# Two-layer modulated trunk: gated linear recurrence, top-k sparse attention, squared-ReLU feed-forward

A Trainium2 kernel in Tile, and a series of changes to it. Each change is traced through the code, then its result is given.

The activations are kept transposed, as eight tiles of 128 channels by 512 tokens for each half `h`. Matmul operands are split into a float32r high part and a remainder, and `mm3` adds three products into one PSUM tile. Layer 0 runs a gated recurrence through `plan` in `mixer0` and then the FFN; layer 1 scores keys with an indexer, masks all but the top 256 and runs attention, with an FFN after it. Side work is threaded between the main steps: `self.fill` is popped by `pump`, `turns` by `turn_next`, and a generator in `self.bg` is advanced by `mix`. Tile places every semaphore from the order in which the code writes and reads each tile, and gives out slots per tag: 54 for `a`, five each for `wh` and `wl`, four for `ps`, two for `pd`.

## The inputs

The reference program's inputs, by name, type and shape:

~~~text
x: float32 [1, 1024, 1024]
c: float32 [1, 1024]
norm_mix_g: float32 [2, 1024]
norm_ffn_g: float32 [2, 1024]
ada_w: float32 [2, 1024, 6144]
ada_b: float32 [2, 6144]
a_w_in: float32 [1, 1024, 2560]
a_conv_w: float32 [1, 4, 1280]
a_conv_b: float32 [1, 1280]
a_gate_r_w: float32 [1, 5, 256, 256]
a_gate_r_b: float32 [1, 1280]
a_gate_i_w: float32 [1, 5, 256, 256]
a_gate_i_b: float32 [1, 1280]
a_lambda: float32 [1, 1280]
a_w_out: float32 [1, 1280, 1024]
b_w_in: float32 [1, 1024, 1736]
b_q_norm_g: float32 [1, 64]
b_k_norm_g: float32 [1, 64]
b_w_out: float32 [1, 1024, 1024]
ffn_w1: float32 [2, 1024, 4096]
ffn_w2: float32 [2, 4096, 1024]
~~~

## The kernel

This version passes the check below. Parts that the changes do not touch are left out, as marked.

~~~python
from contextlib import ExitStack
import numpy as np
import concourse.bass as bass
import concourse.tile as tile
from concourse import mybir
from concourse.masks import make_identity
FT = mybir.dt.float32
FR = mybir.dt.float32r
BF = mybir.dt.bfloat16
I32 = mybir.dt.int32
AF = mybir.ActivationFunctionType
OP = mybir.AluOpType
AX = mybir.AxisListType
S = 1024
D = 1024
KT = 8
HT = 512
P = 128
FF = 4096
DR = 1280
NBLK = 5
EPS = 1e-6
NEG = -1e30
FLAG = -3e38
DEAD = -1e38
TOPK = 256
GELU_C = 0.7978845608028654
ROPE_INV = [
# ... lines 29 to 36 left out
INS = ["x", "c", "norm_mix_g", "norm_ffn_g", "ada_w", "ada_b", "a_w_in", "a_conv_w", "a_conv_b",
       "a_gate_r_w", "a_gate_r_b", "a_gate_i_w", "a_gate_i_b", "a_lambda", "a_w_out", "b_w_in",
       "b_q_norm_g", "b_k_norm_g", "b_w_out", "ffn_w1", "ffn_w2"]
class Norm:
    def __init__(self, T, h):
        self.T, self.h = T, h
    def sq(self, kt):
        T, nc = self.T, self.T.nc
        x = T.x[self.h, kt]
        if kt == 0:
            self.acc = T.nlong()
            nc.scalar.activation(self.acc, x, AF.Square)
        else:
            sq = T.nshort()
            nc.scalar.activation(sq, x, AF.Square)
            nc.vector.tensor_tensor(self.acc, self.acc, sq, op=OP.add)
    def sq_all(self):
        for kt in range(KT):
            self.sq(kt)
    def stat(self, sums=None):
        T, nc = self.T, self.T.nc
        if sums is None:
            sums = T.ps()[:, 0:4]
            for c in range(4):
                nc.tensor.matmul(sums[:, c:c + 1], self.acc[:, c * P:(c + 1) * P], T.ones[:, 0:1],
                                 start=True, stop=True)
        r = T.small([P, 4], "rs")
        nc.vector.tensor_scalar(r, sums, 1.0 / D, EPS, op0=OP.mult, op1=OP.add)
        r2 = T.small([P, 4], "rs")
        nc.gpsimd.tensor_tensor(r2, r, T.mhalf[:, 0:4], op=OP.pow)
        self.dg = T.nlong()
        for c in range(4):
            nc.vector.tensor_scalar(self.dg[:, c * P:(c + 1) * P], T.ident, r2[:, c:c + 1], None, op0=OP.mult)
    def bc(self, keep=None):
        T, nc = self.T, self.T.nc
        ps = T.ps() if keep is None else T.pd()[:, 0]
        nc.tensor.matmul(ps, T.ones, self.dg, start=True, stop=True)
        if keep is not None:
            self.rstd = keep
            nc.scalar.copy(self.rstd, ps)
        else:
            self.rstd = ps
    def apply1(self, kt, A, sh, first=False):
        T, nc = self.T, self.T.nc
        t = T.nshort()
        hh, hl = T.tileR(), T.tileR()
        a, b = A[:, kt:kt + 1], sh[:, kt:kt + 1]
        if first:
            nc.gpsimd.tensor_tensor(t, T.x[self.h, kt], self.rstd, op=OP.mult)
            nc.scalar.activation(hh, t, AF.Identity, bias=b, scale=a)
            nc.scalar.activation(t, t, AF.Identity, bias=b, scale=a)
            nc.vector.tensor_tensor(hl, t, hh.bitcast(FT), op=OP.subtract)
        else:
            nc.vector.tensor_tensor(t, T.x[self.h, kt], self.rstd, op=OP.mult)
            nc.vector.tensor_scalar(t, t, a, b, op0=OP.mult, op1=OP.add)
            nc.scalar.copy(hh, t)
            nc.gpsimd.tensor_tensor(hl, t, hh.bitcast(FT), op=OP.subtract)
        return hh, hl
    def apply(self, A, sh):
        return [self.apply1(kt, A, sh) for kt in range(KT)]
class FFN:
    NP = FF // 256
    def __init__(self, T, l, g2, hx, tail):
        self.T, self.l, self.g2, self.hx, self.tail = T, l, g2, hx, tail
        self.W1, self.W2, self.H = {}, {}, {}
    def load1(self, p):
        T, w1 = self.T, self.T.i["ffn_w1"]
        self.W1[p] = [T.weights(w1[self.l, q * 512:(q + 1) * 512, p * 256:(p + 1) * 256]
                                .rearrange("(k p) c -> p k c", p=P), [4, 256]) for q in range(2)]
    def load2(self, p, c):
        T, w2 = self.T, self.T.i["ffn_w2"]
        self.W2[p, c] = T.weights(w2[self.l, 2 * p * P:(2 * p + 2) * P, c * 512:(c + 1) * 512]
                                  .rearrange("(j p) c -> p j c", p=P), [2, 512])
    def f1(self, p, h, square="dve", mid={}):
        T, nc = self.T, self.T.nc
        pd = T.pd()
        for kt in range(KT):
            if kt in mid:
                mid[kt]()
            wh, wl = self.W1[p][kt // 4]
            for j in range(2):
                s = slice(j * P, (j + 1) * P)
                T.mm3(pd[:, j], (wh[:, kt % 4, s], wl[:, kt % 4, s]), self.hx[h][kt], kt == 0, kt == KT - 1)
        for j in range(2):
            r = T.tmp("r")
            nc.scalar.activation(r, pd[:, j], AF.Relu)
            if square == "dve":
                nc.vector.tensor_tensor(r, r, r, op=OP.mult)
            else:
                nc.scalar.activation(r, r, AF.Square)
            qh, ql = T.hidR(), T.hidR()
            nc.scalar.copy(qh, r)
            nc.any.tensor_tensor(ql, r, qh.bitcast(FT), op=OP.subtract)
            self.H[p, h, j] = (qh, ql)
            T.pump()
    def f2(self, ps_, h, m0=0, m1=KT, load=False):
        T, nc = self.T, self.T.nc
        kk = [(p, j) for p in ps_ for j in range(2)]
        for m in range(m0, m1):
            if load and m % 4 == 0:
                for p in ps_:
                    self.load2(p, m // 4)
            ps = T.ps()
            s = slice(m % 4 * P, (m % 4 + 1) * P)
            for k, (p, j) in enumerate(kk):
                wh, wl = self.W2[p, m // 4]
                T.mm3(ps, (wh[:, j, s], wl[:, j, s]), self.H[p, h, j], k == 0, k == len(kk) - 1)
            xt = T.x[h, m]
            nc.vector.scalar_tensor_tensor(xt, ps, self.g2[:, m:m + 1], xt, op0=OP.mult, op1=OP.add)
            if ps_[-1] == self.NP - 1:
                self.tail(h, m)
            T.pump()
    def single(self, h, p0=0, mid={}, done=0):
        NP = self.NP
        for p in range(p0, min(p0 + 4, NP)):
            if p >= p0 + done:
                self.load1(p)
                self.f1(p, h, "act", mid)
        for p in range(p0, NP, 2):
            self.f2([p, p + 1], h, load=True)
            for q in (p + 4, p + 5):
                if q < NP:
                    self.load1(q)
                    self.f1(q, h, "act", mid)
class Trunk:
    def __init__(self, ctx, tc, ins, out):
        self.ctx, self.tc, self.nc = ctx, tc, tc.nc
        self.i, self.out = ins, out
        nc = self.nc
        self.const = ctx.enter_context(tc.tile_pool(name="const", bufs=1))
        self.wp = ctx.enter_context(tc.tile_pool(name="wp", bufs=5))
        self.smp = ctx.enter_context(tc.tile_pool(name="smp", bufs=6))
        self.np = ctx.enter_context(tc.tile_pool(name="np", bufs=3))
        self.act = ctx.enter_context(tc.tile_pool(name="act", bufs=54))
        self.psum = ctx.enter_context(tc.tile_pool(name="psum", bufs=8, space=bass.MemoryType.PSUM))
        self.dram = ctx.enter_context(tc.tile_pool(name="dram", bufs=1, space=bass.MemoryType.DRAM))
        self.tp = None
        self.n = 0
        self.x, self.xd = {}, {}
        self.fill = []
        self.fillpe = []
        self.bg, self.rate, self.due = None, 1, 0
        self.lo = [1]
        self.ada_late = []
        self.ident = self.const.tile([P, P], FT, name="ident")
        make_identity(nc, self.ident)
        self.identR = self.const.tile([P, P], FR, name="identR")
        nc.vector.tensor_copy(self.identR, self.ident)
        self.ones = self.const.tile([P, P], FT, name="ones")
        nc.vector.memset(self.ones, 1.0)
        self.mhalf = self.const.tile([P, 32], FT, name="mhalf")
        nc.vector.memset(self.mhalf, -0.5)
    def nm(self, s):
        self.n += 1
        return f"{s}{self.n}"
    def ps(self):
        return self.psum.tile([P, 512], FT, name=self.nm("ps"), tag="ps", bufs=4)
    def pd(self):
        return self.psum.tile([P, 2, 512], FT, name=self.nm("pd"), tag="pd", bufs=2)
    def tile(self):
        return self.act.tile([P, HT], FT, name=self.nm("a"), tag="a")
    def tileR(self):
        return self.act.tile([P, HT], FR, name=self.nm("a"), tag="a")
    def tmp(self, s="t"):
        return self.tp.tile([P, HT], FT, name=self.nm(s), tag="t")
    def tmpR(self, s="t"):
        return self.tp.tile([P, HT], FR, name=self.nm(s), tag="t")
    def nlong(self):
        return self.np.tile([P, HT], FT, name=self.nm("nl"), tag="nl", bufs=4)
    def nshort(self):
        return self.np.tile([P, HT], FT, name=self.nm("ns"), tag="ns")
    def hidR(self):
        return self.tmpR("hid") if self.layer == 0 or self.hidpool else self.tileR()
    def small(self, shape, tag):
        return self.smp.tile(shape, FT, name=self.nm(tag), tag=tag)
    def pepump(self, n=1):
        for _ in range(n):
            if self.fillpe:
                self.fillpe.pop(0)()
    def mix(self, w=1):
        self.due += w * self.rate
        while self.due >= 1 and self.bg is not None:
            self.due -= 1
            if next(self.bg, self) is self:
                self.bg = None
    def finish(self):
        for _ in self.bg or ():
            pass
        self.bg = None
    def pump(self, n=1):
        for _ in range(n):
            if self.fill:
                self.fill.pop(0)()
    def drain(self):
        while self.fill:
            self.fill.pop(0)()
    def weights(self, srcs, shape):
        nc = self.nc
        raw = self.wp.tile([P] + shape, FT, name=self.nm("raw"), tag="raw", bufs=3)
        if not isinstance(srcs, list):
            srcs = [(Ellipsis, srcs)]
        for idx, src in srcs:
            nc.sync.dma_start(raw if idx is Ellipsis else raw[idx], src)
        wh = self.wp.tile([P] + shape, FR, name=self.nm("wh"), tag="wh")
        wl = self.wp.tile([P] + shape, FR, name=self.nm("wl"), tag="wl")
        nc.scalar.copy(wh, raw)
        self.lo.append(self.lo.pop(0))
        eng = nc.gpsimd if self.lo[-1] else nc.vector
        eng.tensor_tensor(wl, raw, wh.bitcast(FT), op=OP.subtract)
        return wh, wl
    def mm3(self, out, w, x, start, stop):
        pe = self.nc.tensor
        (wh, wl), (xh, xl) = w, x
        pe.matmul(out, wh, xh, start=start, stop=False)
        pe.matmul(out, wh, xl, start=False, stop=False)
        pe.matmul(out, wl, xh, start=False, stop=stop)
    def params(self):
        nc, i = self.nc, self.i
        self.col = self.const.tile([P, 224], FT, name="col")
# ... lines 256 to 277 left out
        self.cond = self.const.tile([P, 8], FT, name="cond")
        nc.vector.scalar_tensor_tensor(self.cond, th, 1.0, col[:, 0:8], op0=OP.add, op1=OP.mult)
        nc.vector.tensor_scalar(self.cond, self.cond, 0.5, None, op0=OP.mult)
    def lru_params(self):
        nc, col = self.nc, self.col
        hb = self.const.tile([P, 20], FT, name="hb")
# ... lines 284 to 303 left out
        sp = self.const.tile([P, 20], FT, name="sp")
# ... lines 305 to 310 left out
    def ada_fill(self, chunks):
        todo = []
        for c in chunks:
            macs, fin = self.ada(*c)
            todo += macs[:3] + self.ada_late + macs[3:]
            self.ada_late = [fin]
        self.fill += todo + [lambda: None] * 3 + self.ada_late
        self.ada_late = []
    def ada(self, l, j, gain=None):
        nc = self.nc
        m = self.const.tile([P, KT], FT, name=f"mod{l}{j}")
        self.mod[l, j] = m
        st = {}
        def mac(k):
            if k == 0:
                st["acc"] = [self.tile(), self.tile()]
            s = self.cond[:, k:k + 1]
            for c in range(2):
                r = self.tile()
                o = j * D + c * 512
                nc.scalar.dma_start(r, self.i["ada_w"][l, k * P:(k + 1) * P, o:o + 512])
                a = st["acc"][c]
                if k == 0:
                    nc.vector.tensor_scalar(a, r, s, None, op0=OP.mult)
                else:
                    nc.vector.scalar_tensor_tensor(a, r, s, a, op0=OP.mult, op1=OP.add)
        def fin():
            t = self.small([P, KT], "adat")
            for c in range(2):
                ps = self.ps()
                for b in range(4):
                    nc.tensor.transpose(ps[:, b * P:(b + 1) * P], st["acc"][c][:, b * P:(b + 1) * P], self.ident)
                nc.vector.tensor_reduce(t[:, c * 4:c * 4 + 4], ps.rearrange("p (b k) -> p b k", b=4),
                                        axis=AX.X, op=OP.add)
            if gain is None:
                nc.vector.tensor_tensor(m, t, self.ada_b(l, j), op=OP.add)
            else:
                t2 = self.small([P, KT], "adat")
                nc.vector.tensor_tensor(t2, t, self.ada_b(l, j), op=OP.add)
                nc.vector.scalar_tensor_tensor(m, t2, 1.0, gain, op0=OP.add, op1=OP.mult)
        return [lambda k=k: mac(k) for k in range(KT)], fin
    def load_x(self, h, pool):
        tk = {}
        for t in range(4):
            r = (h * 4 + t) * P
            tk[t] = pool.tile([P, D], FT, name=self.nm("st"), tag="st")
            self.nc.sync.dma_start(tk[t], self.i["x"][0, r:r + P])
        return lambda t, kt: tk[t] if kt is None else tk[t][:, kt * P:(kt + 1) * P]
    def turn_x(self, h, tk):
        nc = self.nc
        for kt in range(KT):
            ps = self.ps()
            for t in range(4):
                nc.tensor.transpose(ps[:, t * P:(t + 1) * P], tk(t, kt), self.ident)
            self.x[h, kt] = self.tile()
            nc.vector.tensor_copy(self.x[h, kt], ps)
    def startup(self, pool, norm, normb):
        nc, V, A = self.nc, self.nc.vector, self.nc.scalar
        A0 = self.mod[0, 1] = self.const.tile([P, KT], FT, name="mod01")
        S0 = self.mod[0, 0] = self.const.tile([P, KT], FT, name="mod00")
        def raw():
            return pool.tile([P, D], FT, name=self.nm("st"), tag="st")
# ... lines 373 to 383 left out
        wt, ad = {}, {}
        def load(kt):
            c0 = kt * P
            a = []
# ... lines 388 to 400 left out
        def mac(kt):
            s = pool.tile([P, 2 * P], FT, name=self.nm("ma"), tag="ma", bufs=2)
# ... lines 403 to 426 left out
        for kt in range(KT):
            h.append(norm.apply1(kt, A0, S0, first=True))
            wh = self.wp.tile([P, 768], FR, name=self.nm("wh"), tag="wh")
            wl = self.wp.tile([P, 768], FR, name=self.nm("wl"), tag="wl")
# ... lines 431 to 446 left out
    def mixer0(self, hx, g1, tail, first, plan):
# ... lines 448 to 450 left out
        halo = self.const.tile([P, 10, 3], FT, name="halo")
        last = self.const.tile([P, 10], FT, name="hlast")
        def wcols(c0):
            return [self.weights(w_in[0, q * 512:(q + 1) * 512, c0:c0 + 256].rearrange("(k p) c -> p k c", p=P),
                                 [4, 256]) for q in range(2)]
# ... lines 456 to 495 left out
        def lru(u, h):
# ... lines 497 to 521 left out
            for m in range(2):
# ... lines 523 to 525 left out
                hs = self.tmp("hs")
                V.tensor_tensor_scan(hs, a, b, 0.0 if h == 0 else last[:, f:f + 1], op0=OP.mult, op1=OP.add)
                if h == 0:
                    V.tensor_copy(last[:, f:f + 1], hs[:, HT - 1:HT])
                V.scalar_tensor_tensor(hs, hs, 0.5, gt[u, m], op0=OP.mult, op1=OP.mult)
                yh, yl = self.tileR(), self.tileR()
                A.copy(yh, hs)
                G.tensor_tensor(yl, hs, yh.bitcast(FT), op=OP.subtract)
                Y[u, h, m] = (yh, yl)
        def oproj(u, h):
            W = [self.weights(w_out[0, (2 * u + j) * P:(2 * u + j + 1) * P, :], [D]) for j in range(2)]
            for m in range(KT):
                ps = self.ps()
                s = slice(m * P, (m + 1) * P)
# ... lines 540 to 548 left out
        conv(1, 0, first[2])
        for k, step in enumerate(plan):
            if callable(step):
                step()
            else:
                {"c": conv, "g": gate, "l": lru, "o": oproj}[step[0]](int(step[1]), int(step[2]))
            self.pump(2 if k < 3 else 1)
    def l1_consts(self):
        nc, pool = self.nc, self.l1p
        self.K = [[self.tileR()] for k in range(4)]
        self.Vt = pool.tile([P, 8, P], FR, name="Vt")
        self.wi = pool.tile([P, 8, 8], FT, name="wi")
        self.qtab = [pool.tile([P, 8, 64], FT, name=f"qtab{k}") for k in range(2)]
        cm = pool.tile([P, 256], BF, name="cm")
        nc.gpsimd.memset(cm, 0.0)
        nc.gpsimd.affine_select(cm[:, 128:256], cm[:, 128:256], pattern=[[-1, P]], base=0, channel_multiplier=1,
                                compare_op=OP.is_ge, fill=NEG)
        self.mask = {0: cm[:, 128:256], 1: cm}
        self.rstd_b = pool.tile([P, HT], FT, name="rstd_b")
        self.ktab = {}
        gq = pool.tile([P, 64], FT, name="gq")
        gk = pool.tile([P, 64], FT, name="gk")
        for g, n in ((gq, "b_q_norm_g"), (gk, "b_k_norm_g")):
            src = self.i[n]
            nc.scalar.dma_start(g, bass.AP(tensor=src.tensor, offset=src.offset, ap=[[0, P], [1, 64]]))
        nc.vector.tensor_scalar(gq, gq, 0.125, None, op0=OP.mult)
        def load_base():
            base = [self.tile(), self.tile()]
            for b, n in zip(base, ("rope_c", "rope_s")):
                nc.scalar.dma_start(b.rearrange("p (t d) -> p t d", d=64),
                                    self.i[n].rearrange("(t p) d -> p t d", p=P))
            return base
        def fold(dst, b, g, k, t0, n):
            bv = b.rearrange("p (t d) -> p t d", d=64)[:, t0:t0 + n]
            if k == 0:
                gb = g.rearrange("p (o d) -> p o d", o=1).to_broadcast([P, n, 64])
                nc.vector.tensor_tensor(dst, bv, gb, op=OP.mult)
            else:
                for e in range(2):
                    gb = g[:, 32 - 32 * e:64 - 32 * e].rearrange("p (o d) -> p o d", o=1).to_broadcast([P, n, 32])
                    s = slice(32 * e, 32 * e + 32)
                    nc.vector.tensor_tensor(dst[:, :, s], bv[:, :, s], gb, op=OP.mult)
        def ktabs(h, base):
            for k in range(2):
                t = self.tile()
                tv = t.rearrange("p (t e d) -> p t e d", t=4, e=2)
                fold(tv[:, :, 0], base[k], gk, k, 4 * h, 4)
                nc.gpsimd.tensor_copy(tv[:, :, 1], base[k].rearrange("p (t d) -> p t d", d=64)[:, 4 * h:4 * h + 4])
                self.ktab[k, h] = tv
        def second_half():
            for k in self.K:
                k.append(self.tileR())
            ktabs(1, load_base())
        self.second_half = second_half
        base = load_base()
        for k in range(2):
            fold(self.qtab[k], base[k], gq, k, 0, 8)
        ktabs(0, base)
    def rope(self, x, C, Sn, n):
        V = self.nc.vector
        s = self.tile()[:, 0:n * 64].rearrange("p (n d) -> p n d", d=64)
        V.tensor_tensor(s[:, :, 0:32], x[:, :, 32:64], Sn[:, :, 0:32], op=OP.mult)
        V.tensor_tensor(s[:, :, 32:64], x[:, :, 0:32], Sn[:, :, 32:64], op=OP.mult)
        V.tensor_tensor(x, x, C, op=OP.mult)
        V.tensor_tensor(x, x, s, op=OP.add)
        return x
    def proj_tok(self, hx, t, W, n):
        ps = self.ps()
        s = slice((t % 4) * P, (t % 4 + 1) * P)
        pe = self.nc.tensor
        for kt in range(KT):
            hh, hl = hx[kt]
            wh, wl = W[kt // 2]
            a, b = wh[:, kt % 2, 0:n], wl[:, kt % 2, 0:n]
            pe.matmul(ps[:, 0:n], hh[:, s], a, start=kt == 0, stop=False)
            pe.matmul(ps[:, 0:n], hh[:, s], b, start=False, stop=False)
            pe.matmul(ps[:, 0:n], hl[:, s], a, start=False, stop=kt == KT - 1)
            yield
        return ps
    def b_cols(self, pieces):
        n = sum(b - a for a, b in pieces)
        W = []
# ... lines 631 to 633 left out
                src = self.i["b_w_in"][0, q * 256:(q + 1) * 256, a:b].rearrange("(k p) c -> p k c", p=P)
                srcs.append(((slice(None), slice(None), slice(o, o + b - a)), src))
                o += b - a
            W.append(self.weights(srcs, [2, n]))
        return W, n
    def rstd_cols(self, ss, n, div):
        V = self.nc.vector
        r, y, t = (self.small([P, n], "rq") for _ in range(3))
        V.tensor_scalar(r, ss, 1.0 / div, EPS, op0=OP.mult, op1=OP.add)
        yi = y.bitcast(I32)
        V.tensor_scalar(yi, r.bitcast(I32), 1, None, op0=OP.arith_shift_right)
        V.tensor_scalar(yi, yi, -1, 0x5F3759DF, op0=OP.mult, op1=OP.add)
        for _ in range(3):
            V.scalar_tensor_tensor(t, y, -0.5, y, op0=OP.mult, op1=OP.mult)
            V.tensor_tensor(t, t, r, op=OP.mult)
            V.scalar_tensor_tensor(y, t, 1.5, y, op0=OP.add, op1=OP.mult)
        return y
    def split_heads(self, r, nh, parity):
        nc = self.nc
        out = []
        for g in range(nh // 4):
            rv = r.rearrange("p (i e) d -> p e i d", e=2)[:, g] if parity else r[:, 4 * g:4 * g + 4]
            z = self.tileR()
            zv = z.rearrange("p (i e) -> p i e", i=4)
            nc.scalar.copy(zv[:, :, 0:64], rv)
            nc.gpsimd.tensor_tensor(zv[:, :, 64:128], rv, zv[:, :, 0:64].bitcast(FT), op=OP.subtract)
            out.append(z)
        return out
    def turn4(self, z, dst):
# ... lines 663 to 666 left out
        if isinstance(dst, list):
            for b in range(4):
                nc.scalar.copy(dst[b], ps[:, b * P:(b + 1) * P])
        else:
            nc.scalar.copy(dst, ps)
    def kv_steps(self, h, hx):
        nc, V, A, G = self.nc, self.nc.vector, self.nc.scalar, self.nc.gpsimd
        W = []
        def step(t):
            if not W:
                W.extend(self.b_cols([(1024, 1280), (1664, 1736)]))
            ps = yield from self.proj_tok(hx, t, *W)
            A.copy(self.Vt[:, t, 0:64], ps[:, 64:128])
            V.tensor_tensor(self.Vt[:, t, 64:128], ps[:, 64:128], self.Vt[:, t, 0:64].bitcast(FT), op=OP.subtract)
            V.tensor_scalar(self.wi[:, t], ps[:, 320:328], 8.0 ** -0.5 * 0.125, None, op0=OP.mult)
            if t >= 2:
                self.qi[t] = self.tile()
                A.copy(self.qi[t][:, 0:128], ps[:, 128:256])
            kk = self.smp.tile([P, 2, 64], FT, name=self.nm("kk"), tag="kk", bufs=2)
            ss = self.small([P, 1], "ss")
            A.activation(kk[:, 0], ps[:, 0:64], AF.Square, accum_out=ss)
            rs = self.rstd_cols(ss, 1, 64)
            A.copy(kk[:, 1], ps[:, 256:320])
            A.activation(kk[:, 0], ps[:, 0:64], AF.Identity, scale=rs)
            r = self.rope(kk, self.ktab[0, h][:, t % 4], self.ktab[1, h][:, t % 4], 2)
            z = self.tileR()
            zv = z.rearrange("p (l e u d) -> p l e u d", l=2, e=2, u=2)
            for u in range(2):
                A.copy(zv[:, 0, :, u], r)
                G.tensor_tensor(zv[:, 1, :, u], r, zv[:, 0, :, u].bitcast(FT), op=OP.subtract)
            dst = [k[t // 4][:, (t % 4) * P:(t % 4 + 1) * P] for k in self.K]
            return [lambda: self.turn4(z, dst)]
        return [lambda t=t: step(t) for t in range(4 * h, 4 * h + 4)]
    def qi_steps(self, h, hx):
        A = self.nc.scalar
        W = []
        def step(t):
            if not W:
                W.extend(self.b_cols([(1280, 1664)]))
            ps = yield from self.proj_tok(hx, t, *W)
            A.copy(self.qi[t][:, 128:512], ps[:, 0:384])
            Ci = self.ktab[0, h][:, t % 4, 1:2].to_broadcast([P, 8, 64])
            Si = self.ktab[1, h][:, t % 4, 1:2].to_broadcast([P, 8, 64])
            r = self.rope(self.qi[t].rearrange("p (n d) -> p n d", d=64), Ci, Si, 8)
            zs = self.split_heads(r, 8, False)
            self.qiT[t] = [self.tileR(), self.tileR()]
            return [lambda z=z, d=d: self.turn4(z, d) for z, d in zip(zs, self.qiT[t])]
        return [lambda t=t: step(t) for t in range(max(2, 4 * h), 4 * h + 4)]
    def q_group(self, h, g, hx):
        nc, V, A, pe = self.nc, self.nc.vector, self.nc.scalar, self.nc.tensor
        W, _ = self.b_cols([(512 * g, 512 * g + 512)])
# ... lines 718 to 735 left out
        for t in range(4):
            T = 4 * h + t
# ... lines 738 to 745 left out
            def turn(p, T=T, zs=zs):
                self.turn4(zs[p], self.qT[T, g, p])
                self.turned.add((T, g, p))
            out.append([lambda p=p, turn=turn: turn(p) for p in range(2)])
        return out
    def idx_steps(self, t):
        nc, V, A = self.nc, self.nc.vector, self.nc.scalar
        L = (t + 1) * P
        def step(hd):
            if hd == 0:
                self.sc[t] = self.scp.tile([P, L], FT, name=f"sc{t}")
            sc = self.sc[t]
            q = self.qiT[t][hd // 4][:, (hd % 4) * P:(hd % 4 + 1) * P]
            ps = self.ps2(L)
            for c0 in range(0, L, 512):
                n = min(512, L - c0)
                nc.tensor.matmul(ps[:, c0:c0 + n], q, self.K[1][c0 // 512][:, 0:n], start=True, stop=False)
                nc.tensor.matmul(ps[:, c0:c0 + n], q, self.K[3][c0 // 512][:, 0:n], start=False, stop=True)
            w = self.wi[:, t, hd:hd + 1]
            if hd == 0:
                V.tensor_scalar(sc, ps[:, 0:L], 0.0, w, op0=OP.max, op1=OP.mult)
            else:
                for c0 in range(0, L, 512):
                    n = min(512, L - c0)
                    r = self.tmp("ir")
                    A.activation(r[:, 0:n], ps[:, c0:c0 + n], AF.Relu)
                    V.scalar_tensor_tensor(sc[:, c0:c0 + n], r[:, 0:n], w, sc[:, c0:c0 + n], op0=OP.mult, op1=OP.add)
            if hd == 7:
                nc.gpsimd.affine_select(sc[:, t * P:L], sc[:, t * P:L], pattern=[[-1, P]], base=0,
                                        channel_multiplier=1, compare_op=OP.is_ge, fill=DEAD)
        return [lambda hd=hd: step(hd) for hd in range(8)]
    def ps2(self, L):
        return self.ps() if L <= 512 else self.pd().rearrange("p a b -> p (a b)")
    def topk_steps(self, t):
        nc, V = self.nc, self.nc.vector
        sc = self.sc[t]
        L = (t + 1) * P
        self.mask[t] = sc
        def step():
            m8 = self.small([P, 8], "m8")
            V.max(m8, sc)
            V.match_replace(sc, m8, sc, FLAG)
        def fin():
            V.tensor_scalar(sc, sc, 2 * DEAD, NEG, op0=OP.is_gt, op1=OP.mult)
        return [step] * (TOPK // 8) + [fin]
    def attention(self, h, before=None):
        nc, V, A, G, pe = self.nc, self.nc.vector, self.nc.scalar, self.nc.gpsimd, self.nc.tensor
        units = [(t, g, p) for g in range(2) for t in range(4 * h, 4 * h + 4) for p in range(2)]
        O = {}
# ... lines 795 to 800 left out
        def qk(u, i0):
            t, g, p = u
            L = (t + 1) * P
# ... lines 804 to 811 left out
            for e in range(step):
# ... lines 813 to 819 left out
                if wide:
                    s = self.wp.tile([P, S], FT, name=self.nm("s"), tag=("wh", "wl")[i % 2])
# ... lines 822 to 839 left out
        def turn(u, kt):
            ps = self.ps()
            for i in range(4):
                pe.transpose(ps[:, i * P:(i + 1) * P], st[u, i][:, kt * P:(kt + 1) * P], self.ident)
            ph, pl = self.np.tile([P, HT], FR, name=self.nm("nl"), tag="nl", bufs=4), self.tmpR("pl")
            A.copy(ph, ps)
            V.tensor_tensor(pl, ps, ph.bitcast(FT), op=OP.subtract)
            st[u, "p", kt] = (ph, pl)
        def pv(u, kt):
# ... lines 849 to 857 left out
            if p == 0:
                O[t, g] = self.tile()
# ... lines 860 to 869 left out
        def cost(u):
            return 4 if wide or u[0] >= 2 else u[0] + 1
        done, live, self.units = 0, 0.0, 0
        pvq = []
        for k, u in enumerate(units):
            nk = u[0] + 1
            for kt in range(nk):
                want = 4 * k + 4 * kt / nk + 6 if wide else len(heads) * step
                while done * step < want and done < len(heads) and live + cost(heads[done][0]) * step / 4 <= slots:
                    live += cost(heads[done][0]) * step / 4
                    qk(*heads[done])
                    done += 1
                    self.mix(step / 2)
                turn(u, kt)
                self.mix()
                pvq.append((u, kt))
                if len(pvq) > 2:
                    pv(*pvq.pop(0))
                    self.mix()
            live -= cost(u)
            self.units = k + 1
            self.pump()
        while pvq:
            pv(*pvq.pop(0))
    def out_weights(self, g, ch):
        return [self.weights(self.i["b_w_out"][0, q * 256:(q + 1) * 256, ch * 512:(ch + 1) * 512]
                             .rearrange("(k p) c -> p k c", p=P), [2, 512]) for q in (2 * g, 2 * g + 1)]
    def proj_out(self, h, g1, g, tail=None):
        for ch in range(2):
            W = self.out_weights(g, ch)
            for mi in range(4):
                m = 4 * ch + mi
                ps = self.ps()
                s = slice(mi * P, (mi + 1) * P)
                for k in range(4):
                    wh, wl = W[k // 2]
                    self.mm3(ps, (wh[:, k % 2, s], wl[:, k % 2, s]), self.OT[4 * g + k], k == 0, k == 3)
                    yield
                xt = self.x[h, m]
                self.nc.vector.scalar_tensor_tensor(xt, ps, g1[:, m:m + 1], xt, op0=OP.mult, op1=OP.add)
                if tail:
                    tail(h, m)
    def spill(self, h, m):
        if (h, m) not in self.xd:
            self.xd[h, m] = self.dram.tile([P, HT], FT, name=f"xd{h}{m}")
        self.nc.sync.dma_start(self.xd[h, m], self.x[h, m])
    def reload(self, h):
        for m in range(KT):
            self.x[h, m] = self.tile()
            self.nc.sync.dma_start(self.x[h, m], self.xd[h, m])
    def store(self, h):
        nc = self.nc
        for t in range(4):
            for c in range(2):
                ps = self.ps()
                for b in range(4):
                    nc.tensor.transpose(ps[:, b * P:(b + 1) * P], self.x[h, 4 * c + b][:, t * P:(t + 1) * P],
                                        self.ident)
                o = self.tmp("o")
                (nc.scalar.copy if (t + c) % 2 else nc.vector.tensor_copy)(o, ps)
                r = h * 4 + t
                (nc.scalar if h == 0 else nc.sync).dma_start(
                    self.out[0, r * P:(r + 1) * P, c * 512:(c + 1) * 512], o)
    def run(self):
        tc = self.tc
        mod = self.mod = {}
        N = {}
        hm, hf = {}, {}
        def pool(st, name, bufs):
            return st.enter_context(tc.tile_pool(name=name, bufs=bufs))
        def sqs(key):
            def tail(h, m):
                if m == 0:
                    N[key, h] = Norm(self, h)
                N[key, h].sq(m)
            return tail
        def none(h, m):
            pass
        turns = []
        def steps(fs, lag=2):
            run(feed(fs, lag))
        def run(gen):
            for _ in gen:
                pass
        def feed_q(h, g, hx):
            turns.extend((yield from self.q_group(h, g, hx)))
        def feed(fs, lag=2):
            for f in fs:
                turns.append((yield from f()))
                while len(turns) > lag:
                    turn_next()
                yield
        def turn_next():
            for g in turns.pop(0):
                g()
        def flush():
            while turns:
                turn_next()
        self.turn_next, self.turned = turn_next, set()
        NJ = 8
        sq1 = sqs("m1")
        def tail(h, m):
            sq1(h, m)
            self.spill(h, m)
        self.layer = 0
        N["m0", 0], N["m0", 1] = Norm(self, 0), Norm(self, 1)
        with ExitStack() as st:
            hm[0], first = self.startup(pool(st, "start", 9), N["m0", 0], N["m0", 1])
        F = FFN(self, 0, None, hf, None)
        with ExitStack() as st:
            self.tp = pool(st, "tmp0", 19)
            self.lru_params()
            macs, fin = self.ada(0, 2)
            self.fill += macs + [fin]
            self.ada_fill([(0, 4, self.gffn(0)), (0, 3), (0, 5)])
            self.pump(4)
            def nB():
                N["m0", 1].bc()
                hm[1] = N["m0", 1].apply(mod[0, 1], mod[0, 0])
            def nA():
                N["f0", 0].bc()
                hf[0] = N["f0", 0].apply(mod[0, 4], mod[0, 3])
            def f1(p):
                self.drain()
                F.load1(p)
                F.f1(p, 0)
            def f1b():
                def bcB():
                    N["f0", 1].bc()
                    hf[1] = N["f0", 1].apply(mod[0, 4], mod[0, 3])
                F.load1(1)
                F.f1(1, 0, mid={4: lambda: N["f0", 1].stat(), 6: bcB})
            plan = ["g10", "l00", "l10", "c20", "o00", "g20", "o10", "l20",
                    "c30", "g30", "o20", "l30", nB, "c40", "g40", "o30", "l40",
                    "c01", "g01", "o40", "l01", "c11", "g11", "o01", "l11", "c21", "g21", "o11", "l21",
                    lambda: N["f0", 0].stat(), "c31", "g31", "c41", "o21", "l31", "g41", "l41", nA, "o31",
                    lambda: f1(0), "o41", f1b]
            self.mixer0(hm, lambda: mod[0, 2], sqs("f0"), first, plan)
            self.drain()
            F.g2, F.tail = mod[0, 5], tail
            self.ada_fill([(1, 1, self.gmix(1)), (1, 0), (1, 2), (1, 4, self.gffn(1)), (1, 3), (1, 5)])
            F.load2(0, 0), F.load2(0, 1)
            F.f1(0, 1), F.f1(1, 1)
            for p in range(NJ):
                if p:
                    F.load2(p, 0), F.load2(p, 1)
                for h in range(2):
                    F.f2([p], h)
                if p + 2 < NJ:
                    F.load1(p + 2)
                    F.f1(p + 2, 0), F.f1(p + 2, 1)
            self.drain()
            F.single(0, NJ)
        self.layer = 1
        l1 = self.ctx.enter_context(ExitStack())
        self.l1p = pool(l1, "l1", 1)
        self.scp = self.l1p
        with ExitStack() as st:
            self.tp = pool(st, "tmpt", 12)
            self.hidpool = self.tp
            self.qi, self.qiT, self.qT, self.sc = {}, {}, {}, {}
            hm[0] = []
            def start():
                N["m1", 0].bc()
                hm[0] += N["m1", 0].apply(mod[1, 1], mod[1, 0])
                self.l1_consts()
            def idx(t):
                flush()
                for f in self.idx_steps(t):
                    f()
                self.fill += self.topk_steps(t)
            N["m1", 0].stat()
            F.load1(NJ)
            F.f1(NJ, 1)
            start()
            blocks = [lambda: steps(self.kv_steps(0, hm[0]), 4),
                      lambda: (flush(), steps(self.qi_steps(0, hm[0]), 4)),
                      lambda: idx(2), lambda: idx(3), lambda: None,
                      lambda: (flush(), run(feed_q(0, 0, hm[0])))]
            for p in range(NJ, F.NP):
                if p + 1 < F.NP:
                    F.load1(p + 1)
                    F.f1(p + 1, 1)
                F.load2(p, 0), F.load2(p, 1)
                F.f2([p], 1)
                if blocks:
                    blocks.pop(0)()
            self.hidpool = None
            self.lo = [1, 0]
            N["m1", 1].stat()
            for k, _ in enumerate(feed_q(0, 1, hm[0])):
                if k == 3:
                    N["m1", 1].bc(keep=self.rstd_b)
                    hm[1] = N["m1", 1].apply(mod[1, 1], mod[1, 0])
                    self.second_half()
            self.drain()
            def background():
                yield from feed(self.kv_steps(1, hm[1]), 2)
                yield from feed(self.qi_steps(1, hm[1]), 2)
                flush()
                self.reload(0)
                while self.units < 8 + 1:
                    yield
                yield from self.proj_out(0, mod[1, 2], 0)
            self.bg, self.rate = background(), 1
            self.attention(0)
            self.finish()
            flush()
        with ExitStack() as st:
            self.scp = pool(st, "sc", 1)
            self.tp = pool(st, "tmp1", 5)
            self.lo = [0]
            run(self.proj_out(0, mod[1, 2], 1, sqs("f1")))
            N["f1", 0].stat()
            idx(4), idx(5)
            N["f1", 0].bc()
            hf[0] = N["f1", 0].apply(mod[1, 4], mod[1, 3])
            idx(6), idx(7)
            def tail1(h, m):
                if m == 0:
                    self.reload(1)
                if m == 3:
                    hm[2] = N["m1", 1].apply(mod[1, 1], mod[1, 0])
            self.lo = [1]
            FFN(self, 1, mod[1, 5], hf, tail1).single(0)
            self.lo = [1, 0]
            run(feed_q(1, 0, hm[2]))
            run(feed_q(1, 1, hm[2]))
            self.lo = [1]
            self.store(0)
            flush()
            def before(u):
                t = u[0]
                while len(self.fill) > 33 * (7 - t):
                    self.pump()
            self.attention(1, before)
            self.reload(1)
            run(self.proj_out(1, mod[1, 2], 0))
            run(self.proj_out(1, mod[1, 2], 1, sqs("f1")))
            N["f1", 1].stat()
            N["f1", 1].bc()
            hf[1] = N["f1", 1].apply(mod[1, 4], mod[1, 3])
            FFN(self, 1, mod[1, 5], hf, none).single(1)
            self.store(1)
def _rope_tables():
    ang = np.arange(S, dtype=np.float32)[:, None] * np.asarray(ROPE_INV, dtype=np.float32)[None, :]
    c, s = np.cos(ang.astype(np.float64)), np.sin(ang.astype(np.float64))
    return (np.concatenate([c, c], axis=1).astype(np.float32),
            np.concatenate([-s, s], axis=1).astype(np.float32))
def build(nc, aps, out):
    with tile.TileContext(nc) as tc:
        with ExitStack() as ctx:
            Trunk(ctx, tc, aps, out).run()
def kernel(**inputs):
    import concourse.bacc as _bacc
    from concourse.bass_utils import run_bass_kernel_spmd as _run
    nc = _bacc.Bacc("TRN2", target_bir_lowering=False, num_devices=1, dynamic_dma_scratch_size=1024)
    cos, sin = _rope_tables()
    arrays, aps = {}, {}
    for name in INS + ["rope_c", "rope_s"]:
        a = np.ascontiguousarray({"rope_c": cos, "rope_s": sin}[name] if name.startswith("rope") else inputs[name])
        arrays[f"in_{name}_dram"] = a
        aps[name] = nc.dram_tensor(f"in_{name}_dram", a.shape, mybir.dt.from_np(a.dtype), kind="ExternalInput").ap()
    out = nc.dram_tensor("out_0_dram", (1, S, D), FT, kind="ExternalOutput").ap()
# ... lines 1134 to 1137 left out
~~~

## The check

Each version is built for the chip and then run in the instruction-level simulator with its race detector on. The run must end, and the outputs must be finite and agree with the reference within bounds. A version can fail by a data race (a PSUM bank conflict among them), a semaphore race, a deadlock, NaN or inf, wrong values, a read of memory that it has not written, or a refusal by the build. The simulator fills memory that was never written with NaN and refuses most reads of bytes that still belong to an earlier tile. Tile gives a tile its slot at its first write; tiles of one tag take their slots in the order in which the code first writes them, while other ready work may be reordered; a deadlock over slots is found when the kernel is built.

## Change 1, to the kernel above

~~~diff
--- before.py
+++ after.py
@@ -912,7 +912,7 @@
     def spill(self, h, m):
         if (h, m) not in self.xd:
             self.xd[h, m] = self.dram.tile([P, HT], FT, name=f"xd{h}{m}")
-        self.nc.sync.dma_start(self.xd[h, m], self.x[h, m])
+        self.nc.scalar.dma_start(self.xd[h, m], self.x[h, m])
     def reload(self, h):
         for m in range(KT):
             self.x[h, m] = self.tile()
@@ -982,7 +982,6 @@
             macs, fin = self.ada(0, 2)
             self.fill += macs + [fin]
             self.ada_fill([(0, 4, self.gffn(0)), (0, 3), (0, 5)])
-            self.pump(4)
             def nB():
                 N["m0", 1].bc()
                 hm[1] = N["m0", 1].apply(mod[0, 1], mod[0, 0])
~~~

The change issues the DMA in `spill` from the scalar queue rather than the sync queue, and removes `self.pump(4)` ahead of the layer-0 mixer. Two things are to be checked: whether `fin` of `ada(0, 2)` has been emitted from `self.fill` before `oproj(0, 0)` reads `mod[0, 2]`, and whether each sync-queue read of `self.xd` in `reload` waits for the scalar-queue write in `spill`.

`self.fill` opens with the eight `mac` closures of `ada(0, 2)`, then its `fin` as ninth entry; `ada_fill` appends behind them. `fin` is the only writer of `m`, the tile stored as `mod[0, 2]`. In `mixer0` the line `self.pump(2 if k < 3 else 1)` follows each step of `plan`: two entries after `g10`, two after `l00`, two after `l10`, one after `c20`. Step five is `o00`, so 2 + 2 + 2 + 1 = 7 entries are gone when it is written. The eighth goes after `o00`, and `fin` only after `g20`.

The read of `mod[0, 2]` through `g1` therefore precedes its only write in the code. Tile makes the later write wait for the read, and nothing makes the read wait, so `oproj(0, 0)` reads a tile nobody has filled.

`self.xd[h, m]` is a tile of pool `dram`, written in `spill` and read later in `reload`. Tile puts the completion wait between the two DMAs whichever queue issues them, so this place holds.

Verdict: it reads memory that it has not written, or goes out of bounds.

Result: the version read memory that it had not written, or went out of bounds.

~~~text
RuntimeError: Attempt to read data for sbuf tensor mod02_783 (id: 154) accessed memory that's uninitialized
~~~

## Change 2, to the kernel above

~~~diff
--- before.py
+++ after.py
@@ -129,10 +129,13 @@
             nc.any.tensor_tensor(ql, r, qh.bitcast(FT), op=OP.subtract)
             self.H[p, h, j] = (qh, ql)
             T.pump()
-    def f2(self, ps_, h, m0=0, m1=KT, load=False):
+    def f2(self, ps_, h, load=False):
+        for _ in self.f2_steps(ps_, h, load):
+            pass
+    def f2_steps(self, ps_, h, load=False):
         T, nc = self.T, self.T.nc
         kk = [(p, j) for p in ps_ for j in range(2)]
-        for m in range(m0, m1):
+        for m in range(KT):
             if load and m % 4 == 0:
                 for p in ps_:
                     self.load2(p, m // 4)
@@ -146,18 +149,18 @@
             if ps_[-1] == self.NP - 1:
                 self.tail(h, m)
             T.pump()
-    def single(self, h, p0=0, mid={}, done=0):
+            yield
+    def single(self, h, p0=0, p1=NP):
         NP = self.NP
         for p in range(p0, min(p0 + 4, NP)):
-            if p >= p0 + done:
-                self.load1(p)
-                self.f1(p, h, "act", mid)
-        for p in range(p0, NP, 2):
+            self.load1(p)
+            self.f1(p, h, "act")
+        for p in range(p0, p1, 2):
             self.f2([p, p + 1], h, load=True)
             for q in (p + 4, p + 5):
                 if q < NP:
                     self.load1(q)
-                    self.f1(q, h, "act", mid)
+                    self.f1(q, h, "act")
 class Trunk:
     def __init__(self, ctx, tc, ins, out):
         self.ctx, self.tc, self.nc = ctx, tc, tc.nc
@@ -1046,24 +1049,28 @@
                       lambda: (flush(), steps(self.qi_steps(0, hm[0]), 4)),
                       lambda: idx(2), lambda: idx(3), lambda: None,
                       lambda: (flush(), run(feed_q(0, 0, hm[0])))]
-            for p in range(NJ, F.NP):
-                if p + 1 < F.NP:
-                    F.load1(p + 1)
-                    F.f1(p + 1, 1)
-                F.load2(p, 0), F.load2(p, 1)
-                F.f2([p], 1)
+            for p in range(NJ, F.NP - 1):
+                F.load1(p + 1)
+                F.f1(p + 1, 1)
+                if p < F.NP - 2:
+                    F.load2(p, 0), F.load2(p, 1)
+                    F.f2([p], 1)
                 if blocks:
                     blocks.pop(0)()
             self.hidpool = None
             self.lo = [1, 0]
-            N["m1", 1].stat()
-            for k, _ in enumerate(feed_q(0, 1, hm[0])):
-                if k == 3:
-                    N["m1", 1].bc(keep=self.rstd_b)
-                    hm[1] = N["m1", 1].apply(mod[1, 1], mod[1, 0])
-                    self.second_half()
+            run(feed_q(0, 1, hm[0]))
             self.drain()
             def background():
+                for p in (F.NP - 2, F.NP - 1):
+                    F.load2(p, 0), F.load2(p, 1)
+                    yield from F.f2_steps([p], 1)
+                N["m1", 1].stat()
+                for _ in range(4):
+                    yield
+                N["m1", 1].bc(keep=self.rstd_b)
+                hm[1] = N["m1", 1].apply(mod[1, 1], mod[1, 0])
+                self.second_half()
                 yield from feed(self.kv_steps(1, hm[1]), 2)
                 yield from feed(self.qi_steps(1, hm[1]), 2)
                 flush()
@@ -1079,36 +1086,45 @@
             self.scp = pool(st, "sc", 1)
             self.tp = pool(st, "tmp1", 5)
             self.lo = [0]
-            run(self.proj_out(0, mod[1, 2], 1, sqs("f1")))
+            heads = []
+            for t in (4, 5):
+                heads += self.idx_steps(t) + [lambda t=t: self.fill.extend(self.topk_steps(t))]
+            for k, _ in enumerate(self.proj_out(0, mod[1, 2], 1, sqs("f1"))):
+                if k % 2 and heads:
+                    heads.pop(0)()
+                    self.pump()
+            while heads:
+                heads.pop(0)()
             N["f1", 0].stat()
-            idx(4), idx(5)
+            idx(6)
             N["f1", 0].bc()
             hf[0] = N["f1", 0].apply(mod[1, 4], mod[1, 3])
-            idx(6), idx(7)
+            idx(7)
             def tail1(h, m):
-                if m == 0:
-                    self.reload(1)
-                if m == 3:
-                    hm[2] = N["m1", 1].apply(mod[1, 1], mod[1, 0])
+                pass
             self.lo = [1]
-            FFN(self, 1, mod[1, 5], hf, tail1).single(0)
+            F = FFN(self, 1, mod[1, 5], hf, tail1)
+            F.single(0, 0, F.NP - 2)
+            self.reload(1)
+            hm[2] = N["m1", 1].apply(mod[1, 1], mod[1, 0])
             self.lo = [1, 0]
             run(feed_q(1, 0, hm[2]))
             run(feed_q(1, 1, hm[2]))
             self.lo = [1]
-            self.store(0)
-            flush()
             def before(u):
                 t = u[0]
                 while len(self.fill) > 33 * (7 - t):
                     self.pump()
+            self.bg, self.rate = F.f2_steps([F.NP - 2, F.NP - 1], 0, True), 1
             self.attention(1, before)
+            self.finish()
             self.reload(1)
             run(self.proj_out(1, mod[1, 2], 0))
             run(self.proj_out(1, mod[1, 2], 1, sqs("f1")))
             N["f1", 1].stat()
             N["f1", 1].bc()
             hf[1] = N["f1", 1].apply(mod[1, 4], mod[1, 3])
+            self.store(0)
             FFN(self, 1, mod[1, 5], hf, none).single(1)
             self.store(1)
 def _rope_tables():
~~~

The change moves the loop of `f2` into a generator `f2_steps`, runs the last two FFN blocks as background work inside both attentions with weights loaded there, and reorders index, reload and store steps. Two things are to be checked: whether tags `wh` and `wl` can serve `load2` beside the score tiles of `attention(1, before)`, and whether tag `a` holds the deferred `H`, `x[0]`, `hm[2]` and query tiles together.

Score tiles carry `tag=("wh", "wl")[i % 2]`, and `turn` reads them for every kt, five times for the first unit, t = 4. `want` is 6 scores at kt 0 and 6.8 at kt 1, so, `slots` permitting, scores then hold four of five `wh` slots. Six scores at `self.mix(step / 2)` give three advances and the mix after the first `turn` a fourth: m = 0 to 3. At m = 4 `self.load2(p, m // 4)` runs for p = 14, taking the fifth slot, and for p = 15, which waits.

`kk` begins with p = 14, so each accumulator is opened and then stays open for `W2[15, 1]`. m = 4, 5 and 6 keep three of four `ps` slots, and m = 7 stands ahead of the turn of kt 3 in that tag. The load waits for a score, the score for the turns of kt 3 and 4, those for `ps`, and `ps` for the load.

In tag `a`, `K`, `H` and `x[0]` take eight each, `hm[2]` sixteen and one group's `zs` eight: 48 of 54. That place holds.

Verdict: it deadlocks.

Result: the version deadlocked.

~~~text
DeadlockException: Deadlock detected!
Tile wh3430_16307 (needed by I-16309, InstTensorCopy from kernel.py::245) is waiting for a slot of tag 'wh' of pool 'wp' (bufs=5); all of that tag's slots are held by s3367_16104, s3387_16163, s3401_16210, s3419_16281, wh3427_16301.
Tile raw4171_18730 (needed by I-18731, InstDMACopy from kernel.py::242) is waiting for a slot of tag 'raw' of pool 'wp' (bufs=3); all of that tag's slots are held by raw3429_16305, raw4161_18662, raw4164_18668.
Tile ps3448_16389 (needed by I-16390, InstMatmult from kernel.py::253) is waiting for a slot of tag 'ps' of pool 'psum' (bufs=4); all of that tag's slots are held by ps3432_16311, ps3440_16343, ps3445_16369, ps3447_16386.
If the tiles on a line above must be live at the same time, raise bufs= for their tag or give some of them another tag.
[cut]
~~~

## Change 3, to the kernel above

~~~diff
--- before.py
+++ after.py
@@ -605,7 +605,7 @@
             fold(self.qtab[k], base[k], gq, k, 0, 8)
         ktabs(0, base)
     def rope(self, x, C, Sn, n):
-        V = self.nc.vector
+        V, G = self.nc.vector, self.nc.gpsimd
         s = self.tile()[:, 0:n * 64].rearrange("p (n d) -> p n d", d=64)
         V.tensor_tensor(s[:, :, 0:32], x[:, :, 32:64], Sn[:, :, 0:32], op=OP.mult)
         V.tensor_tensor(s[:, :, 32:64], x[:, :, 0:32], Sn[:, :, 32:64], op=OP.mult)
@@ -637,17 +637,12 @@
             W.append(self.weights(srcs, [2, n]))
         return W, n
     def rstd_cols(self, ss, n, div):
-        V = self.nc.vector
-        r, y, t = (self.small([P, n], "rq") for _ in range(3))
-        V.tensor_scalar(r, ss, 1.0 / div, EPS, op0=OP.mult, op1=OP.add)
-        yi = y.bitcast(I32)
-        V.tensor_scalar(yi, r.bitcast(I32), 1, None, op0=OP.arith_shift_right)
-        V.tensor_scalar(yi, yi, -1, 0x5F3759DF, op0=OP.mult, op1=OP.add)
-        for _ in range(3):
-            V.scalar_tensor_tensor(t, y, -0.5, y, op0=OP.mult, op1=OP.mult)
-            V.tensor_tensor(t, t, r, op=OP.mult)
-            V.scalar_tensor_tensor(y, t, 1.5, y, op0=OP.add, op1=OP.mult)
-        return y
+        nc = self.nc
+        r = self.small([P, n], "rq")
+        nc.vector.tensor_scalar(r, ss, 1.0 / div, EPS, op0=OP.mult, op1=OP.add)
+        r2 = self.small([P, n], "rq")
+        nc.gpsimd.tensor_tensor(r2, r, self.mhalf[:, 0:n], op=OP.pow)
+        return r2
     def split_heads(self, r, nh, parity):
         nc = self.nc
         out = []
~~~

The change replaces the integer-seeded Newton iteration in `rstd_cols` with a GpSimd `pow` against `self.mhalf`, and names `G` in `rope` without using it. Two things are to be checked: whether `self.mhalf[:, 0:n]` matches the shape of `r` for every caller's `n`, and whether `r2` equals the inverse square root within bounds and keeps its `rq` slot until its last reader.

`r` and `r2` are both `[P, n]` tiles from `self.small`, and `self.mhalf` is `[P, 32]`, filled with -0.5 by `nc.vector.memset`. `kv_steps` calls with n = 1. A group in `q_group` is 512 columns wide, eight heads of 64, so its four `t` give at most 32. `self.mhalf[:, 0:n]` therefore has exactly the shape of `r` for any n up to 32, and every operand lies in SBUF, which GpSimd can reach.

`r` is `ss` times 1/64 plus `EPS` for the key, a sum of squares plus a positive constant, so its base is positive and `OP.pow` with -0.5 gives the inverse square root directly. `Norm.stat` uses the same instruction on `T.mhalf[:, 0:4]`. The Newton form only approximated this value.

Tag `rq` has six slots. A call took three tiles and now takes two, so the six slots now cover three calls. `r` is released after the `pow`; `r2` is released after its last reader, in `kv_steps` the activation with `scale=rs`, and Tile makes the next writer of that slot wait. The name `G` in `rope` issues nothing.

Verdict: it passes the check.

Result: the version passed the check.

## Change 4, on top of change 3

~~~diff
--- before.py
+++ after.py
@@ -7,10 +7,10 @@
 FT = mybir.dt.float32
 FR = mybir.dt.float32r
 BF = mybir.dt.bfloat16
-I32 = mybir.dt.int32
 AF = mybir.ActivationFunctionType
 OP = mybir.AluOpType
 AX = mybir.AxisListType
+ET = mybir.EngineType
 S = 1024
 D = 1024
 KT = 8
@@ -126,7 +126,7 @@
                 nc.scalar.activation(r, r, AF.Square)
             qh, ql = T.hidR(), T.hidR()
             nc.scalar.copy(qh, r)
-            nc.any.tensor_tensor(ql, r, qh.bitcast(FT), op=OP.subtract)
+            nc.gpsimd.tensor_tensor(ql, r, qh.bitcast(FT), op=OP.subtract)
             self.H[p, h, j] = (qh, ql)
             T.pump()
     def f2(self, ps_, h, m0=0, m1=KT, load=False):
@@ -163,6 +163,7 @@
         self.ctx, self.tc, self.nc = ctx, tc, tc.nc
         self.i, self.out = ins, out
         nc = self.nc
+        ctx.enter_context(tc.manual_schedule(engines={ET.PE, ET.SP}))
         self.const = ctx.enter_context(tc.tile_pool(name="const", bufs=1))
         self.wp = ctx.enter_context(tc.tile_pool(name="wp", bufs=5))
         self.smp = ctx.enter_context(tc.tile_pool(name="smp", bufs=6))
@@ -609,7 +610,7 @@
         s = self.tile()[:, 0:n * 64].rearrange("p (n d) -> p n d", d=64)
         V.tensor_tensor(s[:, :, 0:32], x[:, :, 32:64], Sn[:, :, 0:32], op=OP.mult)
         V.tensor_tensor(s[:, :, 32:64], x[:, :, 0:32], Sn[:, :, 32:64], op=OP.mult)
-        V.tensor_tensor(x, x, C, op=OP.mult)
+        G.tensor_tensor(x, x, C, op=OP.mult)
         V.tensor_tensor(x, x, s, op=OP.add)
         return x
     def proj_tok(self, hx, t, W, n):
@@ -907,7 +908,7 @@
     def spill(self, h, m):
         if (h, m) not in self.xd:
             self.xd[h, m] = self.dram.tile([P, HT], FT, name=f"xd{h}{m}")
-        self.nc.sync.dma_start(self.xd[h, m], self.x[h, m])
+        self.nc.scalar.dma_start(self.xd[h, m], self.x[h, m])
     def reload(self, h):
         for m in range(KT):
             self.x[h, m] = self.tile()
@@ -977,7 +978,6 @@
             macs, fin = self.ada(0, 2)
             self.fill += macs + [fin]
             self.ada_fill([(0, 4, self.gffn(0)), (0, 3), (0, 5)])
-            self.pump(4)
             def nB():
                 N["m0", 1].bc()
                 hm[1] = N["m0", 1].apply(mod[0, 1], mod[0, 0])
~~~

The change puts PE and SP under `manual_schedule`, moves `ql` and one `rope` product to GpSimd and `spill` to the scalar queue, and removes `I32` and `self.pump(4)`. Two things are to be checked: whether the written order on PE and SP lets every tile get its slot, and whether `fin` of `ada(0, 2)` is emitted before `oproj(0, 0)` reads `mod[0, 2]`.

`manual_schedule` names PE and SP, which then keep the order of the code. Inside the loop over `feed_q(0, 1, hm[0])`, `bc(keep=self.rstd_b)` puts a matmul among the projections of `q_group`, but it takes `T.pd()[:, 0]`, from tag `pd` with two slots, not from `ps`. The last `pd` tiles that the printed code takes before it are those of `f1`, whose matmuls stand before it and whose `AF.Relu` reads free them. A load on SP waits for one of three `raw` slots, freed by a copy and a subtraction on other engines. No circle forms here.

`fin` of `ada(0, 2)` is the ninth entry of `self.fill`, behind eight `mac` closures, and alone writes `mod[0, 2]`. With `self.pump(4)` gone the first pops are in `mixer0`: `self.pump(2 if k < 3 else 1)` takes 2, 2, 2 and 1 after `g10`, `l00`, `l10` and `c20`. That is seven when `o00` is written; the ninth goes after `g20`.

`oproj(0, 0)` thus reads `mod[0, 2]` ahead of its only write. Tile orders the write behind the read, so the read meets memory that was never filled.

Verdict: it reads memory that it has not written, or goes out of bounds.

Result: the version read memory that it had not written, or went out of bounds.

~~~text
RuntimeError: Attempt to read data for sbuf tensor mod02_785 (id: 154) accessed memory that's uninitialized
~~~

## Change 5, to the kernel above

~~~diff
--- before.py
+++ after.py
@@ -129,10 +129,13 @@
             nc.any.tensor_tensor(ql, r, qh.bitcast(FT), op=OP.subtract)
             self.H[p, h, j] = (qh, ql)
             T.pump()
-    def f2(self, ps_, h, m0=0, m1=KT, load=False):
+    def f2(self, ps_, h, load=False):
+        for _ in self.f2_steps(ps_, h, load):
+            pass
+    def f2_steps(self, ps_, h, load=False):
         T, nc = self.T, self.T.nc
         kk = [(p, j) for p in ps_ for j in range(2)]
-        for m in range(m0, m1):
+        for m in range(KT):
             if load and m % 4 == 0:
                 for p in ps_:
                     self.load2(p, m // 4)
@@ -146,18 +149,18 @@
             if ps_[-1] == self.NP - 1:
                 self.tail(h, m)
             T.pump()
-    def single(self, h, p0=0, mid={}, done=0):
+            yield
+    def single(self, h, p0=0, p1=NP):
         NP = self.NP
         for p in range(p0, min(p0 + 4, NP)):
-            if p >= p0 + done:
-                self.load1(p)
-                self.f1(p, h, "act", mid)
-        for p in range(p0, NP, 2):
+            self.load1(p)
+            self.f1(p, h, "act")
+        for p in range(p0, p1, 2):
             self.f2([p, p + 1], h, load=True)
             for q in (p + 4, p + 5):
                 if q < NP:
                     self.load1(q)
-                    self.f1(q, h, "act", mid)
+                    self.f1(q, h, "act")
 class Trunk:
     def __init__(self, ctx, tc, ins, out):
         self.ctx, self.tc, self.nc = ctx, tc, tc.nc
@@ -1046,24 +1049,28 @@
                       lambda: (flush(), steps(self.qi_steps(0, hm[0]), 4)),
                       lambda: idx(2), lambda: idx(3), lambda: None,
                       lambda: (flush(), run(feed_q(0, 0, hm[0])))]
-            for p in range(NJ, F.NP):
-                if p + 1 < F.NP:
-                    F.load1(p + 1)
-                    F.f1(p + 1, 1)
-                F.load2(p, 0), F.load2(p, 1)
-                F.f2([p], 1)
+            for p in range(NJ, F.NP - 1):
+                F.load1(p + 1)
+                F.f1(p + 1, 1)
+                if p < F.NP - 2:
+                    F.load2(p, 0), F.load2(p, 1)
+                    F.f2([p], 1)
                 if blocks:
                     blocks.pop(0)()
             self.hidpool = None
             self.lo = [1, 0]
-            N["m1", 1].stat()
-            for k, _ in enumerate(feed_q(0, 1, hm[0])):
-                if k == 3:
-                    N["m1", 1].bc(keep=self.rstd_b)
-                    hm[1] = N["m1", 1].apply(mod[1, 1], mod[1, 0])
-                    self.second_half()
+            run(feed_q(0, 1, hm[0]))
             self.drain()
             def background():
+                for p in (F.NP - 2, F.NP - 1):
+                    F.load2(p, 0), F.load2(p, 1)
+                    yield from F.f2_steps([p], 1)
+                N["m1", 1].stat()
+                for _ in range(4):
+                    yield
+                N["m1", 1].bc(keep=self.rstd_b)
+                hm[1] = N["m1", 1].apply(mod[1, 1], mod[1, 0])
+                self.second_half()
                 yield from feed(self.kv_steps(1, hm[1]), 2)
                 yield from feed(self.qi_steps(1, hm[1]), 2)
                 flush()
@@ -1079,36 +1086,47 @@
             self.scp = pool(st, "sc", 1)
             self.tp = pool(st, "tmp1", 5)
             self.lo = [0]
-            run(self.proj_out(0, mod[1, 2], 1, sqs("f1")))
+            heads = []
+            for t in (4, 5):
+                heads += self.idx_steps(t) + [lambda t=t: self.fill.extend(self.topk_steps(t))]
+            for k, _ in enumerate(self.proj_out(0, mod[1, 2], 1, sqs("f1"))):
+                if k % 2 and heads:
+                    heads.pop(0)()
+                    self.pump()
+            while heads:
+                heads.pop(0)()
             N["f1", 0].stat()
-            idx(4), idx(5)
+            idx(6)
             N["f1", 0].bc()
             hf[0] = N["f1", 0].apply(mod[1, 4], mod[1, 3])
-            idx(6), idx(7)
+            idx(7)
             def tail1(h, m):
-                if m == 0:
-                    self.reload(1)
-                if m == 3:
-                    hm[2] = N["m1", 1].apply(mod[1, 1], mod[1, 0])
+                pass
             self.lo = [1]
-            FFN(self, 1, mod[1, 5], hf, tail1).single(0)
+            F = FFN(self, 1, mod[1, 5], hf, tail1)
+            F.single(0, 0, F.NP - 2)
+            self.reload(1)
+            hm[2] = N["m1", 1].apply(mod[1, 1], mod[1, 0])
             self.lo = [1, 0]
             run(feed_q(1, 0, hm[2]))
             run(feed_q(1, 1, hm[2]))
             self.lo = [1]
-            self.store(0)
-            flush()
             def before(u):
                 t = u[0]
                 while len(self.fill) > 33 * (7 - t):
                     self.pump()
+            for p in (F.NP - 2, F.NP - 1):
+                F.load2(p, 0), F.load2(p, 1)
+            self.bg, self.rate = F.f2_steps([F.NP - 2, F.NP - 1], 0), 1
             self.attention(1, before)
+            self.finish()
             self.reload(1)
             run(self.proj_out(1, mod[1, 2], 0))
             run(self.proj_out(1, mod[1, 2], 1, sqs("f1")))
             N["f1", 1].stat()
             N["f1", 1].bc()
             hf[1] = N["f1", 1].apply(mod[1, 4], mod[1, 3])
+            self.store(0)
             FFN(self, 1, mod[1, 5], hf, none).single(1)
             self.store(1)
 def _rope_tables():
~~~

The change moves the loop of `f2` into a generator `f2_steps`, runs the last two FFN blocks as background work inside both attentions, preloads the second's weights, and reorders index, reload and store steps. Two things are to be checked: whether tag `a` holds the deferred `H`, `x[0]`, `hm[2]` and query tiles together, and whether tags `wh` and `wl` can serve the score tiles of `attention(1, before)` beside four preloaded `W2` pairs.

`F.single(0, 0, F.NP - 2)` runs `f1` for all sixteen blocks, since p = 10 takes q = 14 and 15. It leaves `H` of these two: 2 blocks × 2 `j` × 2 parts, 8 tiles of tag `a`. `x[0]` holds 8, `K` 8 and `hm[2]` 16, together 40. The first query group adds two `zs` per `t`, making 48 of 54. The second `feed_q` is the last reader of `hm[2]`, and its projections write PSUM and need no slot of `a`; after it 24 plus 16 query tiles remain. The blocks deferred to `attention(0)` were made with `hidpool` set, so their `H` takes eight of the twelve slots of tag `t`.

Four `load2` calls fill four of five slots in `wh` and in `wl`. Scores 0 and 1 take the fifth ones; 2 and 3 wait for `W2[14, 0]` and `W2[15, 0]`, last read at m = 3. `f2_steps` now loads nothing, so m = 0 to 7 need only a `ps` slot. Where `turn` stands ahead of m = 3, its first write is the transpose of score 0, which is present, and m = 3 takes another of the four slots. m = 3 and m = 7 each return two slots per tag to the scores.

Verdict: it passes the check.

Result: the version passed the check.
